# A change to a kernel

A Trainium2 kernel in raw Bass. Each change is traced through the code before it is run; then its result is given, and at the end why.

## The inputs

From the reference program:

~~~python
D_MODEL = 1024
BATCH = 1
SEQ = 512
DEPTH = 2
CHUNK = 64
HEAD_DIM = 64
ROPE_THETA = 10000.0
EPS = 1e-6
NEG = -1e30
SWA_WINDOW = 128
SWA_CHUNKS = SWA_WINDOW // CHUNK
SWA_Q_HEADS = 8
SWA_KV_HEADS = 2
SWA_GROUP = SWA_Q_HEADS // SWA_KV_HEADS
SWA_WIDTH = SWA_Q_HEADS * HEAD_DIM
SWA_KV_WIDTH = SWA_KV_HEADS * HEAD_DIM
SSM_WIDTH = 256
SSM_GROUP_CH = 16
SSM_GROUPS = SSM_WIDTH // SSM_GROUP_CH
SSM_STATE = 64
SSM_DT_MIN = 1e-3
SSM_DT_MAX = 1e-1
FOX_HEADS = 4
FOX_WIDTH = FOX_HEADS * HEAD_DIM
FOX_BLOCK = 128
MIX_WIDTH = SWA_WIDTH + SSM_WIDTH + FOX_WIDTH
D_FF = 2816
IN_SIZES = (SWA_WIDTH, SWA_KV_WIDTH, SWA_KV_WIDTH, SSM_WIDTH, FOX_WIDTH, FOX_WIDTH, FOX_WIDTH, FOX_HEADS)
IN_WIDTH = sum(IN_SIZES)
IN_SPLITS = tuple(int(s) for s in np.cumsum(IN_SIZES)[:-1])
MIX_SPLITS = (SWA_WIDTH, SWA_WIDTH + SSM_WIDTH)
kernel_name = "hymba_swa_s5_fox_macaron_trunk"
~~~

The reference program's inputs, by name, type and shape:

~~~text
x: float32 [1, 512, 1024]
norm_gains: float32 [2, 6, 1024]
ffn1_gate: float32 [2, 1024, 2816]
ffn1_up: float32 [2, 1024, 2816]
ffn1_down: float32 [2, 2816, 1024]
w_in: float32 [2, 1024, 1796]
swa_sinks: float32 [2, 8]
ssm_lambda_re: float32 [2, 16, 64]
ssm_lambda_im: float32 [2, 16, 64]
ssm_log_dt: float32 [2, 16]
ssm_b_re: float32 [2, 16, 64, 16]
ssm_b_im: float32 [2, 16, 64, 16]
ssm_c_re: float32 [2, 16, 16, 64]
ssm_c_im: float32 [2, 16, 16, 64]
ssm_d: float32 [2, 256]
ssm_glu_w: float32 [2, 256, 256]
ssm_glu_b: float32 [2, 256]
fox_f_bias: float32 [2, 4]
mix_norm_gain: float32 [2, 1024]
w_out: float32 [2, 1024, 1024]
ffn2_gate: float32 [2, 1024, 2816]
ffn2_up: float32 [2, 1024, 2816]
ffn2_down: float32 [2, 2816, 1024]
~~~

## The kernel

This version passes the check below. Parts that the changes do not touch are left out, as marked.

~~~python
from contextlib import ExitStack
import numpy as np
import concourse.bass as bass
from concourse import mybir
F32 = mybir.dt.float32
F32R = mybir.dt.float32r
BF16 = mybir.dt.bfloat16
I32 = mybir.dt.int32
ALU = mybir.AluOpType
ACT = mybir.ActivationFunctionType
AX = mybir.AxisListType
P = 128
SEQ = 512
# ... lines 14 to 19 left out
KH = KF // 2
TOK = SEQ // P
HD = 64
SWA_HEADS, FOX_HEADS = 8, 4
SWA_PAIRS, FOX_PAIRS = SWA_HEADS // 2, FOX_HEADS // 2
# ... lines 25 to 29 left out
SCALE = HD ** -0.5
# ... lines 31 to 63 left out
STAGE_GAIN = (0, 2, 4)
# ... lines 65 to 78 left out
N_SWA = SWA_PAIRS * GROUPS_OF_CHUNKS
ITEMS = [("swa", j, None, g, None) for j in range(SWA_PAIRS) for g in range(GROUPS_OF_CHUNKS)]
ITEMS += [("fox", j, 2 * j + a, i, list(range(i + 1))) for j in range(FOX_HEADS // 2) for i in range(TOK) for a in range(2)]
N_ITEMS = len(ITEMS)
N_PAIRS = SWA_PAIRS + FOX_PAIRS
def units_of(m):
    return (m, 1) if m < TILE["fc"] else (m, 2) if m == TILE["fc"] else (m + 1, 1)
def bank_of(m):
    if m in IN_BANK0:
        return 0, IN_BANK0.index(m)
    if m in IN_BANK1:
        return 1, IN_BANK1.index(m)
    return {2: 2, 3: 3, 4: 5, 5: 6, TILE["kc0"]: 7, TILE["qc1"]: 6}[m], None
# ... lines 92 to 105 left out
def ahead(s, i):
    pi = s % 3
    half = pi == 1 and i in (2, 3)
    slot = in_slot(i) if pi == 1 else gu_slot(i, s)
    since = ((6, 3, 4, 5, 6, 7, 7) if pi == 1 else (5, 4, 6, 5, 5, 7) if pi else (2, 4, 4, 5, 6, 6) if s else (2, 4, 3, 4, 4, 3))[i]
    return (s // 3) * U_LAYER + STAGE_UNIT[pi] + i, slot, KD // 2 * (half and i == 3), KD // 2 if half and i == 2 else KD, since
def n_first(s):
    return 5 if s % 3 == 1 else 4
def last_item(pr):
    return (pr + 1) * GROUPS_OF_CHUNKS if pr < SWA_PAIRS else N_SWA + (pr - SWA_PAIRS + 1) * 2 * TOK
# ... lines 116 to 140 left out
def build(nc, x, norm_gains, ffn1_gate, ffn1_up, ffn1_down, w_in, swa_sinks, lam_re, lam_im, log_dt,
# ... lines 142 to 148 left out
    with ExitStack() as ctx:
        def sb(name, shape, dt=F32):
            return ctx.enter_context(nc.sbuf_tensor(name, shape, dt))
        def sem(name):
            return ctx.enter_context(nc.semaphore(name))
        hT = sb("hT", [P, KD, SEQ])
        with ExitStack() as alias:
            hrow = alias.enter_context(nc.sbuf_tensor("hrow", [P, KD, SEQ], F32))
# ... lines 157 to 166 left out
        sig = sb("sig", [P, 2, SEQ])
        full = sb("full", [P, 2, SEQ])
        sq = sb("sq", [P, 2, SEQ])
# ... lines 170 to 179 left out
        sinks = sb("sinks", [P, DEPTH, SWA_PAIRS])
        nsinks = sb("nsinks", [P, DEPTH, SWA_PAIRS])
# ... lines 182 to 188 left out
        rrow = sb("rrow", [P, TOK])
# ... lines 190 to 193 left out
        with ExitStack() as alias:
            alias.enter_context(nc.sbuf_tensor("par_head", [P, 8, SEQ], F32))
            par = alias.enter_context(nc.sbuf_tensor("par", [P, 2, SEQ], F32))
            maskf = alias.enter_context(nc.sbuf_tensor("maskf", [P, K_COS - K_CAUSAL], F32))
            alias.enter_context(nc.sbuf_tensor("par_rest", [P, 12 * SEQ - (K_COS - K_CAUSAL)], F32))
            xrow = alias.enter_context(nc.sbuf_tensor("xrow", [P, KD, SEQ], F32))
        with ExitStack() as setup:
            def at(name, shape):
                return setup.enter_context(nc.sbuf_tensor(name, shape, F32))
# ... lines 203 to 223 left out
        qa = sb("qa", [P, SWA_PAIRS, SEQ])
# ... lines 225 to 237 left out
        va = sb("va", [P, TOK, P])
        vc = sb("vc", [P, FOX_PAIRS, TOK, P])
        vT = sb("vT", [P, SEQ])
        cosr = sb("cosr", [P, 2, SEQ])
# ... lines 242 to 257 left out
        gelu_tiles = [(sig[:, 0, :], sig[:, 1, :]), (rot[:, 0, :], rot[:, 1, :])]
        branch_r = [hst[:, 0, :], hst[:, 1, :], gst[:, 0, :]]
        ps = [ctx.enter_context(nc.psum_tensor(f"ps{b}", [P, SEQ], F32)) for b in range(8)]
# ... lines 261 to 284 left out
        yv = sem("gained_output_ready")
# ... lines 286 to 311 left out
        dve_c = sem("vector_step")
# ... lines 313 to 348 left out
        swp = sem("swapped_halves_ready")
        qk_rdy = sem("rotated_tile_ready")
# ... lines 351 to 381 left out
        s_hcopy = sem("residual_rows_copied")
        s_row = sem("output_rows_transposed")
        s_rowc = sem("output_rows_ready")
        s_out = sem("output_stored")
# ... lines 386 to 395 left out
        def _(sp):
            x_rows = xrow[:, :, :].rearrange("p (t a) n -> p t a n", t=TOK)
            def x_quarter(i):
                sp.dma_start(x_rows[:, :, i // 2, i % 2 * 2 * P:(i % 2 + 1) * 2 * P],
                             x[0].rearrange("(t p) d -> p t d", p=P)[:, :, i * 2 * P:(i + 1) * 2 * P]).then_inc(s_in2[i], 16)
            sp.dma_start(ident[:, :], const[:, K_ID:K_ID + P]).then_inc(s_in, 16)
            x_quarter(0)
            def late_params():
                sp.dma_start(par[R_LRE:R_LRE + 16, 1, 0:P],
                             lam_re.rearrange("l (t g) s -> (l t) (g s)", g=2)).then_inc(s_par, 16)
                sp.dma_start(par[R_LIM:R_LIM + 16, 1, 0:P],
                             lam_im.rearrange("l (t g) s -> (l t) (g s)", g=2)).then_inc(s_par, 16)
                sp.dma_start(par[R_LDT:R_LDT + 16, 1, P:P + 2],
                             log_dt.rearrange("l (t g) -> (l t) g", g=2)).then_inc(s_par, 16)
                sp.dma_start(par[R_B:R_B + 16, 1, 0:P], mix_gain.rearrange("l (k p) -> (l k) p", p=P)).then_inc(s_par, 16)
                sp.dma_start(par[R_B + 16:R_C, 1, 0:P], glu_b.rearrange("l (k p) -> (l k) p", p=P)).then_inc(s_par, 16)
                sp.dma_start(maskf[:, :], const[:, K_CAUSAL:K_COS]).then_inc(s_par, 16)
            def load(n, slot, dst, src):
                sp.wait_ge(w_split, n + 1)
                sp.sem_inc(sp_gate, 1)
                sp.dma_start(dst, src).then_inc(landed[slot], 16)
            def columns(w, l, c0):
                return w[bass.ds(l, 1), :, c0].rearrange("a (k p) f -> p (a k) f", p=P)
            def ffn_loads(l, base_gu, base_down, gate, up, down):
                first = l == 0 and base_gu == U_GU1
                if first:
                    for i in range(4):
                        load(i, i, raw[:, i, 0:KD, :], columns((gate, up)[i % 2], l, slice(i // 2 * P, i // 2 * P + P)))
                        if i == 1:
                            x_quarter(1)
                    x_quarter(2)
                    x_quarter(3)
                    late_params()
                with sp.Fori(1 if first else 0, KF // 2) as j:
                    for i in range(4):
                        load(l * U_LAYER + j * 4 + base_gu + i, i, raw[:, i, 0:KD, :],
                             columns((gate, up)[i % 2], l, bass.ds(j * (2 * P) + (i // 2) * P, P)))
                with sp.Fori(0, KD // 2) as j:
                    for i in range(4):
                        rows = slice((i % 2) * KH * P, (i % 2 + 1) * KH * P)
                        load(l * U_LAYER + j * 4 + base_down + i, i, raw[:, i, :, :],
                             down[bass.ds(l, 1), rows, bass.ds(j * (2 * P) + (i // 2) * P, P)]
                             .rearrange("a (k p) f -> p (a k) f", p=P))
            def mixer_params(l):
                sp.wait_ge(y_used, l * (3 * KD) + KD + 2)
                sp.dma_start(view2(cosr[:, :, :]), const[:, K_COS:K_ALL]).then_inc(m_load, 16)
                sp.dma_start(gluw[:, :, :], glu_w[bass.ds(l, 1)].rearrange("a (k p) n -> p (a k) n", p=P)).then_inc(m_load, 16)
            for l in range(DEPTH):
                ffn_loads(l, U_GU1, U_DOWN1, ffn1_gate, ffn1_up, ffn1_down)
                for m, (_, c0) in enumerate(COLS):
                    u0, nu = units_of(m)
                    nk = KD // nu
                    if u0 == 7:
                        mixer_params(l)
                    for h in range(nu):
                        u = u0 + h
                        load(l * U_LAYER + U_IN + u, u % 4, raw[:, u % 4, 0:nk, :],
                             w_in[bass.ds(l, 1), h * nk * P:(h + 1) * nk * P, c0:c0 + P]
                             .rearrange("a (k p) f -> p (a k) f", p=P))
                with sp.Fori(0, N_OUT // 4) as j:
                    for i in range(4):
# ... lines 457 to 467 stand in the diff
            pe.wait_ge(dve_c, 1)
            for _ in range(SPIN_START):
                pe.matmul(ps[0][:, 0:P], ones[:, :], ones[:, :], start=True, stop=True, skip_group_check=True)
            def turn_x(k):
                if k % 2 == 0:
                    pe.wait_ge(s_in2[k // 2], 16)
                if k >= 4:
                    pe.wait_ge(h_new, k - 3)
                for t in range(TOK):
                    mm = pe.transpose(ps[4 + k % 4][:, t * P:(t + 1) * P],
                                      xrow[:, 2 * t + k // 4, (k % 4) * P:(k % 4 + 1) * P], ident[:, :])
                mm.then_inc(s_xt, 1)
            def turn_params():
                pe.wait_ge(s_set, 1)
                pe.wait_ge(h_new, 7)
                pe.transpose(ps[PARAM_BANK][:, 0:R_C], par[0:R_C, 1, 0:P], ident[0:R_C, 0:R_C]).then_inc(s_set2, 1)
            pe.wait_ge(s_in, 16 * 2)
            pe.transpose(ps[3][:, 0:96], par[0:96, 0, 0:P], ident[0:96, 0:96]).then_inc(s_set2, 1)
            for _ in range(SPIN_X[0]):
                pe.matmul(ps[2][:, 0:P], ones[:, :], ones[:, :], start=True, stop=True, skip_group_check=True)
            for k in range(2):
                turn_x(k)
            for _ in range(SPIN_X[1]):
                pe.matmul(ps[2][:, 0:P], ones[:, :], ones[:, :], start=True, stop=True, skip_group_check=True)
            def three(bank, slot, kw, kx, first, last):
                pe.matmul(bank, w_tile(True, slot, kw), xh[:, kx, :], start=first, stop=False)
                pe.matmul(bank, w_tile(True, slot, kw), xl[:, kx, :], start=False, stop=False)
                return pe.matmul(bank, w_tile(False, slot, kw), xh[:, kx, :], start=False, stop=last)
            def unit_x(n, slot, bank, k0=0, nk=KD, between=None):
                pe.wait_ge(w_split, n + RAW_SLOTS + 1)
                for k in range(nk):
                    if k == 3 and between is not None:
                        between()
                    mm = three(bank, slot, k, k0 + k, k0 + k == 0, k0 + k == KD - 1)
                mm.then_inc(unit_done, 1)
            def first_four(cols, xn, s):
                seen = set()
                order = FIRST if s else FIRST0
                if s:
                    for cols_h in (FIRST_HALF, SECOND_HALF):
                        first = cols_h is FIRST_HALF
                        for k in range(HALVED):
# ... lines 510 to 513 left out
                            for u in ALL4:
                                if u not in seen:
                                    seen.add(u)
# ... lines 517 to 531 left out
                for step, (ks, us_) in enumerate(order):
# ... lines 533 to 537 left out
                    for u in us_:
                        if u not in seen:
                            seen.add(u)
# ... lines 541 to 566 left out
            def post_sum_first(s):
                pe.wait_ge(sq_h0, s + 1)
                pe.matmul(ps[POST_BANK][:, FIRST_HALF], ones[:, :], sq[:, 1, FIRST_HALF], start=False, stop=True,
                          skip_group_check=True).then_inc(post_h0, 1)
            def post_sum_second(s):
                pe.wait_ge(sq_rdy, s * KD + KD)
                pe.matmul(ps[POST_BANK][:, SECOND_HALF], ones[:, :], sq[:, 1, SECOND_HALF], start=False, stop=True,
# ... lines 574 to 665 left out
                        if halves and i >= 2:
                            down_halves(i, slot)
                            continue
                        bank = ps[DOWN[i // 2]][:, :]
                        for k in range(KH):
                            f = (i % 2) * KH + k
                            pe.matmul(bank, wh[:, slot, k, :], Hh[:, f, :], start=(f == 0), stop=False)
                            pe.matmul(bank, wh[:, slot, k, :], Hl[:, f, :], start=False, stop=False)
                            mm = pe.matmul(bank, wl[:, slot, k, :], Hh[:, f, :], start=False, stop=(f == KF - 1))
                        mm.then_inc(unit_done, 1)
                last = l == DEPTH - 1 and f_ffn == 1
                down_pair(0, True)
                if last:
                    residual_rows((0, 1))
                    down_pair(1, False)
                    residual_rows((2, 3))
                with pe.Fori(2 if last else 1, KD // 2 if last else KD // 2 - 1) as j:
                    down_pair(j, False)
                if last:
                    output_rows(l * (3 * KD) + d_base)
                else:
                    down_pair(KD // 2 - 1, False, True)
            def residual_rows(ts):
                pe.wait_ge(h_new, DEPTH * 3 * KD)
                pe.wait_ge(gu_free, DEPTH * 2 * KF + 2)
                for t in ts:
                    if t >= 2:
                        pe.wait_ge(s_hcopy, 2 * t - 2)
                    for half in range(2):
                        for k in range(4):
                            mm = pe.transpose(ps[2 * (t % 2) + half][:, k * P:(k + 1) * P],
                                              hT[:, 4 * half + k, t * P:(t + 1) * P], ident[:, :])
                        mm.then_inc(s_hrow, 1)
            def output_rows(dn):
                def turn_y(t, half):
                    for k in range(4):
# ... lines 702 to 711 stand in the diff
                              start=(t == 0), stop=False, skip_group_check=True)
                pe.wait_ge(sq_rdy, dn + KD)
                for t in range(TOK):
# ... lines 715 to 722 stand in the diff
                turn_y(3, 1)
            def mixer(l):
                base = l * U_LAYER + U_IN
                def bank_free(m):
                    b, place = bank_of(m)
                    if place is not None:
                        pe.wait_ge(proj_free[b], l * len((IN_BANK0, IN_BANK1)[b]) + place + 1)
                def project(m, between=None):
                    b, place = bank_of(m)
                    bank_free(m)
                    u0, nu = units_of(m)
                    for h in range(nu):
                        unit_x(base + u0 + h, in_slot(u0 + h), ps[b][:, :], h * (KD // nu), KD // nu, between)
                def project_part(m, q0, q1):
                    b, place = bank_of(m)
                    u = units_of(m)[0]
                    if q0 == 0:
                        bank_free(m)
                        if m == TILE["kc0"]:
                            pe.wait_ge(y0_rdy, l * 2 + 2)
                        if m == TILE["qc1"]:
                            pe.wait_ge(v_rdy, l * 3 + 2)
                        pe.wait_ge(w_split, base + u + RAW_SLOTS + 1)
                    for k in range(q0 * (KD // 4), q1 * (KD // 4)):
                        mm = three(ps[b][:, :], in_slot(u), k, k, k == 0, k == KD - 1)
                    if q1 == 4:
                        mm.then_inc(unit_done, 1)
                def values(v):
                    pe.wait_ge(vt_rdy, l * 3 + v + 1)
                    for t in range(TOK):
                        mm = pe.transpose(ps[VT_BANK[v]][:, t * P:(t + 1) * P], vT[:, t * P:(t + 1) * P], ident[:, :])
                    mm.then_inc(vt_mm, 1)
                def shifted_values():
                    pe.wait_ge(f_x, l + 1)
                    for t in range(TOK - 1):
                        mm = pe.transpose(ps[VS_BANK][:, t * P:(t + 1) * P], vT[:, CHUNK + t * P:CHUNK + (t + 1) * P], ident[:, :])
                    mm.then_inc(vs_mm, 1)
                def ssm_in():
                    pe.wait_ge(mat_ld, (l + 1) * 16)
                    pe.wait_ge(u_ld, (l + 1) * (16 * CL))
                    pe.wait_ge(qk_rdy, l * (1 + SWA_PAIRS) + 2)
# ... lines 764 to 791 left out
                def scores(n):
# ... lines 793 to 797 left out
                    if kind == "swa":
                        if n == 0:
                            pe.wait_ge(vs_rdy, l + 1)
                        if i == 0:
                            pe.wait_ge(qk_rdy, l * (1 + SWA_PAIRS) + 2 + j)
# ... lines 803 to 830 left out
                def attend(n):
                    kind, j, h, i, keys = ITEMS[n]
                    pe.wait_ge(pt_rdy, l * N_ITEMS + n + (1 if kind == "swa" else 2))
                    pr = j if kind == "swa" else SWA_PAIRS + j
# ... lines 835 to 840 left out
                    if i == 0 and pr >= 2:
                        pe.wait_ge(o_free, l * N_PAIRS + (pr if pr >= SWA_PAIRS else pr - 1))
# ... lines 843 to 866 left out
                def fox_sum(d):
                    pe.wait_ge(b_sq, l * KD + d + 1)
                    pe.matmul(ps[BRANCH[2][0]][:, :], ones[:, :], sq[:, d % 2, :], start=(d == 6), stop=(d == 7)).then_inc(b_mm, 1)
                def glu():
                    pe.wait_ge(y_ld, (l + 1) * 16)
                    pe.wait_ge(o_free, l * N_PAIRS + SWA_PAIRS - 1)
# ... lines 873 to 963 left out
        def _(act):
            act.dma_start(par[0:96, 0, 0:P], norm_gains.rearrange("l g (k p) -> (l g k) p", p=P)).then_inc(s_in, 16)
            act.wait_ge(dve_c, 2)
# ... lines 967 to 973 left out
            def ssm_functions():
# ... lines 975 to 978 left out
                act.activation(ssm[:, 9, :], ssm[:, 7, :], ACT.Sin, scale=0.5).then_inc(s_act0, 1)
# ... lines 980 to 990 left out
            def root(total, width, r, lns, ln_count, done):
                act.activation(r, total, ACT.Ln, bias=eps_t[:, :], scale=1.0 / width).then_inc(lns, 1)
                act.wait_ge(lns, ln_count)
                act.activation(r, r, ACT.Exp, scale=-0.5).then_inc(done, 1)
            def x_half(s, d, cols_h, ready, count, done):
                l, pi = s // 3, s % 3
                act.wait_ge(ready, count)
                act.activation(xh[:, d, cols_h], hT[:, d, cols_h], ACT.Copy,
                               scale=prm[:, bass.ds(l * 48 + STAGE_GAIN[pi] * KD + d, 1)]).then_inc(done, 1)
            def square_half(s, last_unit, which):
# ... lines 1001 to 1006 left out
                act.activation(sq[:, 1, cols_h], ps[b][:, cols_h], ACT.Square).then_inc(sq_rdy if which else sq_h0, 1)
            def post_norm(s):
                if s + 1 == 3 * DEPTH:
                    act.wait_ge(post_sum, s + 1)
                    root(ps[POST_BANK][:, 0:TOK], D_MODEL, rrow[:, :], ln_rdy, s * 2 + 2, post_r)
# ... lines 1012 to 1021 left out
            def square_in(s, d):
# ... lines 1023 to 1026 left out
                act.activation(sq[:, d % 2, :], hT[:, d, :], ACT.Square).then_inc(psq, 1)
            def pre_norm(s):
# ... lines 1029 to 1031 left out
                for d in range(HALVED, KD if s else 0):
                    act.wait_ge(h_new, s * KD + d + 1)
                    act.activation(xh[:, d, :], hT[:, d, :], ACT.Copy,
                                   scale=prm[:, bass.ds(l * 48 + STAGE_GAIN[pi] * KD + d, 1)]).then_inc(x_hi, 1)
# ... lines 1036 to 1053 left out
            def square_out(dn, last_unit, bank):
                act.wait_ge(unit_done, last_unit + SPLIT_SLOTS + 1)
                act.wait_ge(y_used, dn + 1)
                act.activation(sq[:, bank % 2, :], ps[bank][:, :], ACT.Square).then_inc(sq_rdy, 1)
            def ssm_matrix(l, step):
                act.wait_ge(z_mm, l * STEPS + step + 1)
                bank = ps[SET_BANK[step % 2]]
                if step == 0:
                    for h in range(2):
                        r = slice(64 * h, 64 * h + 64)
                        act.activation(cblk[r, :, :, 1 - h, :].rearrange("p r t c -> p (r t) c"),
                                       ident[r, 0:16].unsqueeze(1).to_broadcast([64, 2 * ST, 16]), ACT.Copy,
                                       scale=0.0).then_inc(act_c, 1)
                        for ri in range(2):
                            src = bank[r, ri * 2 * P:(ri + 1) * 2 * P].rearrange("p (t g c) -> p t g c", g=2, c=16)
                            act.activation(cblk[r, ri, :, h, :], src[:, :, h, :], ACT.Copy,
                                           scale=-1.0 if ri else 1.0).then_inc(act_c, 1)
                    for ri in range(2):
                        for h in range(2):
                            r = slice(64 * h, 64 * h + 64)
                            src = bank[r, ri * 2 * P:(ri + 1) * 2 * P].rearrange("p (t g c) -> p t g c", g=2, c=16)
                            last = act.activation(cT[r, ri, :, :], src[:, :, h, :], ACT.Copy, scale=-1.0 if ri else 1.0)
# ... lines 1076 to 1086 left out
            def residual_rows(t):
                for half in range(2):
                    act.wait_ge(s_hrow, 2 * t + half + 1)
                    act.activation(hrow[:, 2 * t + half, :], ps[2 * (t % 2) + half][:, :], ACT.Copy).then_inc(s_hcopy, 1)
            def ffn(l, base_gu, base_down, f_ffn, d_base):
                def silu(fn):
                    act.wait_ge(si_v, fn * 2 + 1)
                    act.activation(sig[:, 1, :], sig[:, 0, :], ACT.Silu).then_inc(si_a, 1)
# ... lines 1095 to 1121 left out
                    return {u + 3 - 4 * j: step for u, step in STEP_UNIT.items()} if f_ffn == 0 else {}
                four(2, steps(2), 2)
                if f_ffn == 0:
                    for j in range(3, SET_J):
                        four(j, steps(j), 0, l + 1 if j == SET_J - 1 else None)
                with act.Fori(3 if f_ffn else SET_J, KF // 2) as j:
                    four(j, {})
                fn = tiles + KF - 1
                def down_pair(j, peeled, rows=()):
                    for i in range(4):
                        n = j * 4 + (l * U_LAYER + base_down + i)
                        split(n, j + (l * U_LAYER + base_down) // 4, i, down_slot(i), KH)
                        if i == 1:
                            for t in rows:
                                residual_rows(t)
                        if peeled and i == 0:
                            silu(fn)
                            function_set(EXP_LN_SET)
                            high(fn, 1, bass.ds(KF - 1, 1))
                        if i % 2 == 1 and not (peeled and i == 1):
                            square_out(j * 2 + (l * (3 * KD) + d_base + i // 2 - 1), n - 2, DOWN[1 - i // 2])
                last = l == DEPTH - 1 and f_ffn == 1
                down_pair(0, True)
                if last:
                    down_pair(1, False, (0, 1))
                    down_pair(2, False, (2, 3))
                with act.Fori(3 if last else 1, KD // 2) as j:
                    down_pair(j, False)
                s = l * 3 + 2 * f_ffn
                if s + 1 < 3 * DEPTH:
                    for i in range(n_first(s + 1)):
                        split_ahead(s + 1, i)
                    square_half(s, l * U_LAYER + base_down + N_DOWN - 1, 0)
                else:
                    square_out(l * (3 * KD) + d_base + KD - 1, l * U_LAYER + base_down + N_DOWN - 1, DOWN[1])
            def mixer(l):
# ... lines 1158 to 1168 stand in the diff
                    dst = va[:, :, :] if v == 0 else vc[:, v - 1, :, :]
                    act.activation(view2(dst), ps[VT_BANK[v]][:, :], ACT.Copy).then_inc(v_rdy, 1)
                    if v == 0:
                        act.wait_ge(vs_mm, l + 1)
                        act.activation(kz[:, 2, 0:(TOK - 1) * P], ps[VS_BANK][:, 0:(TOK - 1) * P], ACT.Copy).then_inc(vs_rdy, 1)
                def forget():
                    r = slice(CUM0, P)
                    act.wait_ge(f_x, l + 1)
                    act.activation(full[r, 0, :], full[r, 1, :], ACT.Abs, bias=fbias[r, bass.ds(l, 1)]).then_inc(f_e, 1)
                    act.wait_ge(f_e, l * 2 + 1)
                    act.activation(full[r, 0, :], full[r, 0, :], ACT.Exp, scale=-1.0).then_inc(f_e, 1)
                    act.wait_ge(f_e, l * 2 + 2)
                    act.activation(full[r, 0, :], full[r, 0, :], ACT.Ln, bias=ones[r, 0:1]).then_inc(f_ln, 1)
                rotated = 0
                for u in range(5, N_AHEAD + 3):
                    if u > 6:
                        split_unit(base + u, in_slot(u))
                    m = u - 3
                    if m > TILE["fc"] and COLS[m][0][:2] in ("ka", "qa"):
                        swap(m, rotated)
                        rotated += 1
                    if m == TILE["fc"] + 2:
                        forget()
                    if m == TILE["va"] + 3:
                        values(0)
                def exps(n):
                    kind, j, h, i, keys = ITEMS[n]
                    act.wait_ge(s_max, l * N_ITEMS + n + 1)
                    b = n % PROBS
                    if kind == "swa":
                        for cc, _ in chunks_of(i):
                            act.activation(prob[:, b, cc * P:(cc + 1) * P], ps[S_BANK[n % 2]][:, cc * P:(cc + 1) * P], ACT.Exp,
                                           bias=stat[:, b, cc:cc + 1], accum_out=stat[:, b, 4 + cc:5 + cc]).then_inc(act_c, 1)
                        act.activation(stat[:, b, 8:12], stat[:, b, 0:4], ACT.Exp, bias=sinks[:, l, j:j + 1]).then_inc(s_exp, 1)
                    else:
                        nk = len(keys) * P
# ... lines 1205 to 1214 left out
                def pair_out(pr):
                    act.wait_ge(pv_mm, l * N_ITEMS + last_item(pr))
                    dst = qa[:, pr, :] if pr < SWA_PAIRS else qf[:, 2 * (pr - SWA_PAIRS), :]
                    act.activation(dst, ps[PV_OF[pr]][:, :], ACT.Copy).then_inc(o_free, 1)
                def square(d):
# ... lines 1220 to 1230 left out
                    act.activation(sq[:, d % 2, :], src, ACT.Square).then_inc(b_sq, 1)
                def sigmoid_of(z, c, done):
                    act.activation(z, z, ACT.Exp, scale=-c).then_inc(gl_a, 1)
# ... lines 1234 to 1236 left out
                    act.activation(z, z, ACT.Exp, scale=-1.0).then_inc(gl_a, 1)
                def gate_step(m, step):
                    z, done = gst[:, m, :], l * 12 + 6
                    if step == 0:
                        act.wait_ge(gl_lg, l * 2 + m + 1)
                        act.activation(z, z, ACT.Exp, scale=-1.0).then_inc(gl_a, 1)
# ... lines 1243 to 1245 left out
                    else:
                        act.wait_ge(gl_a, done + (2, 5)[m])
                        act.activation(z, z, ACT.Exp, scale=-1.0).then_inc(gl_a, 1)
# ... lines 1249 to 1310 left out
            def x_start(k):
                act.wait_ge(s_xt, k + 1)
                act.activation(xh[:, k, :], ps[4 + k % 4][:, :], ACT.Copy, scale=prm[:, k:k + 1]).then_inc(x_hi, 1)
# ... lines 1314 to 1339 left out
        def _(dve):
            V = nc.vector
            steps = [0]
            def link(ins):
                steps[0] += 1
                ins.then_inc(dve_c, 1)
                dve.wait_ge(dve_c, steps[0])
# ... lines 1347 to 1351 left out
            V.memset(ones[:, :], 1.0).then_inc(dve_c, 1)
            V.memset(eps_t[:, :], EPS).then_inc(dve_c, 1)
# ... lines 1354 to 1376 left out
            def ssm_angles():
# ... lines 1378 to 1386 left out
                for c in (C1, C2, C3):
                    link(V.scalar_tensor_tensor(s(TH), s(T1), -c, s(TH), ALU.mult, ALU.add))
# ... lines 1389 to 1391 left out
            def ssm_inverse():
                tt(T1, LR, LR, ALU.mult)
                tt(T2, LI, LI, ALU.mult)
                tt(DEN, T1, T2, ALU.add)
# ... lines 1396 to 1418 left out
            def pre_sum(s, d0=0, d1=KD):
                for d in range(d0, d1):
                    dve.wait_ge(psq, s * KD + d + 1)
                    if d == 1:
                        V.tensor_tensor(acc[:, :], sq[:, 0, :], sq[:, 1, :], ALU.add).then_inc(sq_sum, 1)
                    elif d:
                        dve.wait_ge(sq_sum, s * (KD - 1) + d - 1)
                        V.tensor_tensor(acc[:, :], acc[:, :], sq[:, d % 2, :], ALU.add).then_inc(sq_sum, 1)
            def out_last(l, dn, y, d, half, bank, which):
                dve.wait_ge(sq_rdy, dn + 1)
                V.tensor_scalar(y, ps[bank][:, :], prm[:, bass.ds(l * 48 + which * KD + d, 1)], half,
                                ALU.mult, ALU.mult).then_inc(yv, 1)
                dve.wait_ge(yv, dn + 1)
                dve.sem_inc(y_used, 1)
            def out_tile(l, dn, y, d, half, bank, which, first):
                dve.wait_ge(sq_rdy, dn + 1)
                V.tensor_scalar(y, ps[bank][:, :], prm[:, bass.ds(l * 48 + which * KD + d, 1)], half,
                                ALU.mult, ALU.mult).then_inc(yv, 1)
                if first:
                    V.tensor_copy(acc[:, :], sq[:, bank % 2, :]).then_inc(y_used, 1)
                else:
                    dve.wait_ge(y_used, dn + 2)
                    V.tensor_tensor(acc[:, :], acc[:, :], sq[:, bank % 2, :], ALU.add).then_inc(y_used, 1)
            def out_half(s, y, half, gain, which):
# ... lines 1443 to 1447 left out
                V.tensor_scalar(y(KD - 1, cols_h), ps[b][:, cols_h], prm[:, bass.ds(s // 3 * 48 + gain * KD + KD - 1, 1)], half,
                                ALU.mult, ALU.mult).then_inc(yv if which else yv_h0, 1)
            def post_norm(s, y, half, gain):
                def norm_half0(d):
                    V.tensor_tensor(y(d, FIRST_HALF), y(d, FIRST_HALF), rstd[:, FIRST_HALF], ALU.mult).then_inc(yn_h0, 1)
                    dve.wait_ge(yn_h0, s * HALVED + d + 1)
                    V.tensor_tensor(hT[:, d, FIRST_HALF], hT[:, d, FIRST_HALF], y(d, FIRST_HALF), ALU.add).then_inc(h_new0, 1)
                def norm(d):
# ... lines 1456 to 1458 left out
                    V.tensor_tensor(hT[:, d, cols_h], hT[:, d, cols_h], y(d, cols_h), ALU.add).then_inc(h_new, 1)
# ... lines 1460 to 1465 left out
                dve.wait_ge(yv, s * KD + KD - 1)
# ... lines 1467 to 1472 left out
                out_half(s, y, half, gain, 1)
                dve.wait_ge(yv, s * KD + KD)
# ... lines 1475 to 1483 left out
            def ffn(l, base_gu, base_down, f_ffn, d_base, post_gain):
                def silu(fn, b, between, late=None):
                    V.tensor_tensor(sig[:, 0, :], ps[2 * b][:, :], rstd[:, :], ALU.mult).then_inc(si_v, 1)
                    between()
                    dve.wait_ge(si_a, fn + 1)
                    V.tensor_tensor(sig[:, 1, :], sig[:, 1, :], rstd[:, :], ALU.mult).then_inc(si_v, 1)
                    if late is not None:
                        late()
                def times_up(fn, fb, b, n_up):
                    dve.wait_ge(unit_done, n_up + SPLIT_SLOTS + 1)
                    dve.wait_ge(si_v, fn * 2 + 2)
                    V.tensor_tensor(full[:, fb, :], ps[2 * b + 1][:, :], sig[:, 1, :], ALU.mult).then_inc(h_full, 1)
# ... lines 1496 to 1523 left out
                def powers_step(k):
# ... lines 1525 to 1534 left out
                    step = (lambda: V.tensor_tensor(a, c_i, p_i, ALU.mult), lambda: V.tensor_tensor(b, c_i, p_r, ALU.mult),
                            lambda: V.tensor_tensor(o_r, c_r, p_r, ALU.mult), lambda: V.tensor_tensor(o_i, c_r, p_i, ALU.mult),
                            lambda: V.tensor_tensor(o_r, o_r, a, ALU.subtract if k < 6 else ALU.add),
                            lambda: V.tensor_tensor(o_i, o_i, b, ALU.add) if k < 6 else V.tensor_tensor(o_i, b, o_i, ALU.subtract))
# ... lines 1539 to 1566 left out
                fn = tiles + KF - 1
                def down_pair(j, peeled):
                    for i in range(4):
                        n = j * 4 + (l * U_LAYER + base_down + i)
                        low(n, i, down_slot(i), KH)
                        if peeled and i == 0:
                            dve.wait_ge(unit_done, l * U_LAYER + base_gu + N_GU - 2 + SPLIT_SLOTS + 1)
                            silu(fn, gu_pair(KF - 1), lambda: low_h(fn - 1, 0, bass.ds(KF - 2, 1)))
                            times_up(fn, 1, gu_pair(KF - 1), l * U_LAYER + base_gu + N_GU - 1)
                            low_h(fn, 1, bass.ds(KF - 1, 1))
                        if i % 2 == 1 and not (peeled and i == 1):
                            d = j * 2 + (i // 2 - 1)
                            out_tile(l, d + (l * (3 * KD) + d_base),
                                     yF[:, bass.ds(d, 1), :].rearrange("p a n -> p (a n)"), d, 0.5,
                                     DOWN[1 - i // 2], post_gain, peeled)
                down_pair(0, True)
                with dve.Fori(1, KD // 2) as j:
                    down_pair(j, False)
                s = l * 3 + 2 * f_ffn
                if s + 1 < 3 * DEPTH:
                    for i in range(n_first(s + 1)):
                        low_ahead(s + 1, i)
                    out_half(s, lambda d, c: yF[:, d, c], 0.5, post_gain, 0)
                else:
                    out_last(l, l * (3 * KD) + d_base + KD - 1, yF[:, KD - 1, :], KD - 1, 0.5, DOWN[1], post_gain)
            def mixer(l):
                base = l * U_LAYER + U_IN
                mlink = link
                def complete(m):
                    u0, nu = units_of(m)
                    dve.wait_ge(unit_done, base + u0 + nu - 1 + SPLIT_SLOTS + 1)
                def free(m, done=None, count=0):
                    if bank_of(m)[1] is not None:
                        if done is not None:
                            dve.wait_ge(done, count)
# ... lines 1602 to 1616 stand in the diff
                                    ps[bank_of(m)[0]][:, :].rearrange("p (c j) -> p c j", j=CL),
                                    rstd[:, :].rearrange("p (c j) -> p c j", j=CL), ALU.mult).then_inc(us_rdy, 1)
                    free(m, us_rdy, l * 2 + m + 1)
                def value_columns(m, v):
                    complete(m)
                    if v:
                        dve.wait_ge(vt_mm, l * 3 + v)
                        dve.wait_ge(vs_mm, l + 1)
                    V.tensor_tensor(vT[:, :], ps[bank_of(m)[0]][:, :], rstd[:, :], ALU.mult).then_inc(vt_rdy, 1)
                    free(m, vt_rdy, l * 3 + v + 1)
                def fox_tile(m, order):
                    complete(m)
                    name = COLS[m][0]
                    dst, scale = (qf, SCALE) if name[0] == "q" else (kf, 1.0)
                    if name == "kc0":
                        dve.wait_ge(o_mm, l + 1)
                        dve.wait_ge(sy_mm, l + 1)
                    for a in range(2):
                        rows = slice(HD * a, HD * a + HD)
                        V.scalar_tensor_tensor(dst[0:HD, 2 * int(name[2]) + a, :], ps[bank_of(m)[0]][rows, :], scale,
                                               rstd[rows, :], ALU.mult, ALU.mult).then_inc(fox_rdy if a else dve_c, 1)
                    steps[0] += 1
                    free(m, fox_rdy, l * 4 + order + 1)
                def forget(m):
                    r = slice(CUM0, P)
                    complete(m)
                    mlink(V.tensor_tensor(full[r, 1, :], ps[bank_of(m)[0]][r, :], rstd[r, :], ALU.mult))
                    free(m)
                    dve.sem_inc(f_x, 1)
                def forget_sum():
                    r = slice(CUM0, P)
                    dve.wait_ge(f_ln, l + 1)
                    mlink(V.tensor_scalar(full[r, 1, :], full[r, 1, :], fbias[r, bass.ds(l, 1)], 0.0,
                                          ALU.add, ALU.min))
                    mlink(V.tensor_tensor(full[r, 1, :], full[r, 1, :], full[r, 0, :], ALU.subtract))
                    mlink(V.tensor_tensor_scan(full[r, 0, :], ones[r, 0:1].to_broadcast([32, SEQ]), full[r, 1, :], 0.0,
                                               ALU.mult, ALU.add))
                    mlink(V.tensor_scalar(full[r, 1, :], full[r, 0, :], -1.0, None, ALU.mult))
                    dve.sem_inc(cum_rdy, 1)
                def ssm_turn():
# ... lines 1657 to 1662 left out
                    V.tensor_tensor(rot[:, 0, :], rot[:, 0, :], rot[:, 1, :], ALU.add).then_inc(rot_rdy, 1)
                    V.tensor_tensor(rot[:, 2, :], rot[:, 2, :], rot[:, 3, :], ALU.subtract).then_inc(rot_rdy, 1)
                def ssm_scan():
                    dve.wait_ge(rot_rdy, l * 6 + 6)
                    for ri in range(2):
                        V.tensor_tensor_scan(gst[:, ri, :], dec[:, :, :].rearrange("p t c -> p (t c)"),
                                             rot[:, 2 * ri, :], 0.0, ALU.mult, ALU.add).then_inc(sc_rdy, 1)
                def maxes(n):
# ... lines 1671 to 1673 left out
                    if kind == "swa":
                        mlink(V.tensor_reduce(stat[:, b, 0:4], ps[S_BANK[n % 2]][:, :].rearrange("p (c k) -> p c k", k=P),
# ... lines 1676 to 1681 left out
                def norms(n):
# ... lines 1683 to 1685 left out
                    if kind == "swa":
                        mlink(V.tensor_tensor(stat[:, b, 4:8], stat[:, b, 4:8], stat[:, b, 8:12], ALU.add))
                        mlink(V.reciprocal(stat[:, b, 4:8], stat[:, b, 4:8]))
# ... lines 1689 to 1691 left out
                    else:
                        nk = len(keys) * P
                        mlink(V.reciprocal(stat[:, b, 2:3], stat[:, b, 2:3]))
# ... lines 1695 to 1715 left out
                for i in range(2):
                    mlink(V.tensor_tensor(cosr[:, i, :], cosr[:, i, :], rstd[:, :], ALU.mult))
# ... lines 1718 to 1742 left out
                for s_ in range(N_ITEMS + LAG_N):
# ... lines 1744 to 1756 left out
                    if s_ in GELU_AT:
# ... lines 1758 to 1760 left out
                        mlink(V.tensor_tensor(a2, y, y, ALU.mult))
                        mlink(V.tensor_scalar(a2, a2, 0.044715, 1.0, ALU.mult, ALU.add))
                        mlink(V.tensor_tensor(z, a2, y, ALU.mult))
# ... lines 1764 to 1769 left out
                    if s_ == GLU_AT + 1:
                        dve.wait_ge(gl_mm, l * 2 + 2)
                        for m in range(2):
                            V.tensor_scalar(gst[:, m, :], ps[GLU_BANK[m]][:, :],
                                            prm[:, bass.ds(R_GLUB + l * 2 + m, 1)], -40.0,
                                            ALU.add, ALU.max).then_inc(gl_lg, 1)
# ... lines 1776 to 1781 left out
                    if s_ in ADD_AT:
                        d = ADD_AT[s_]
                        dve.wait_ge(b_sq, l * KD + d + 1)
                        if d in (1, 5):
                            if d == 5:
                                dve.wait_ge(b_mm, l * 4 + 1)
                            V.tensor_tensor(acc[:, :], sq[:, 0, :], sq[:, 1, :], ALU.add).then_inc(b_add, 1)
                        else:
                            dve.wait_ge(b_add, l * 4 + d - 1)
                            V.tensor_tensor(acc[:, :], acc[:, :], sq[:, d % 2, :], ALU.add).then_inc(b_add, 1)
# ... lines 1792 to 1819 left out
            low_ahead(0, 0)
            low_ahead(0, 1)
            x_keep(0)
            x_rest(2)
            x_rest(3)
            x_keep(1)
            low_ahead(0, 2)
            x_keep(2)
            low_ahead(0, 3)
            x_keep(3)
            x_rest(4)
            x_keep(4)
            pre_sum(0, 0, 2)
            x_rest(5)
            x_keep(5)
            spread()
            pre_sum(0, 2, 3)
            x_rest(6)
            x_keep(6)
            pre_sum(0, 3, 4)
            x_rest(7)
            x_keep(7)
            pre_sum(0, 4, KD)
            low_ahead(0, 4)
            ssm_columns()
            ssm_angles()
            low_ahead(0, 5)
            for l in range(DEPTH):
                ffn(l, U_GU1, U_DOWN1, 0, 0, 1)
                post_norm(l * 3, lambda d, c: yF[:, d, c], 0.5, 1)
                mixer(l)
                post_norm(l * 3 + 1, lambda d, c: yM[:, d, c], 1.0, 3)
                ffn(l, U_GU2, U_DOWN2, 1, 2 * KD, 5)
                if l < DEPTH - 1:
                    post_norm(l * 3 + 2, lambda d, c: yF[:, d, c], 0.5, 5)
# ... lines 1855 to 1861 stand in the diff
        def _(pool):
            G = nc.gpsimd
            def await_(semaphore, value):
                pool.wait_ge(semaphore, value)
                pool.sem_inc(pool_gate, 1)
            (LR, LI, LDT, DT, MAG, TH, KK, RR, SN, SH, CS, ABR, ABI, T1, T2, DEN, ZR, ZI) = range(18)
            pool.memset(fbias[:, :], 0.0).then_inc(pool_c, 1)
            pool.wait_ge(pool_c, 1)
            await_(s_in2[3], 16)
            pool.dma_start(fbias[P - FOX_HEADS:P, :], fox_f_bias.rearrange("l h -> h l"),
                           allow_slow_non_contiguous=True).then_inc(s_small, 16)
            pool.dma_start(sinkr[:, :, :].rearrange("p l h -> p (l h)"),
                           swa_sinks.rearrange("l h -> (l h)").unsqueeze(0).to_broadcast([P, DEPTH * SWA_HEADS]))\
                .then_inc(s_small, 16)
            n = [1]
            def settle(ins):
                n[0] += 1
                ins.then_inc(pool_c, 1)
                await_(pool_c, n[0])
            def times(o, x, y, a, b):
                (o_r, o_i), (x_r, x_i), (y_r, y_i) = o, x, y
                G.tensor_tensor(a, x_i, y_i, ALU.mult)
                G.tensor_tensor(b, x_i, y_r, ALU.mult)
                G.tensor_tensor(o_r, x_r, y_r, ALU.mult)
                settle(G.tensor_tensor(o_i, x_r, y_i, ALU.mult))
                G.tensor_tensor(o_r, o_r, a, ALU.subtract)
                settle(G.tensor_tensor(o_i, o_i, b, ALU.add))
            def square_wk():
                G.tensor_tensor(wk[:, 2:4, :], wk[:, 0:2, :], wk[:, 0:2, :], ALU.mult)
                settle(G.tensor_tensor(wk[:, 4, :], wk[:, 0, :], wk[:, 1, :], ALU.mult))
                G.tensor_tensor(wk[:, 0, :], wk[:, 2, :], wk[:, 3, :], ALU.subtract)
                settle(G.tensor_tensor(wk[:, 1, :], wk[:, 4, :], wk[:, 4, :], ALU.add))
            def wk_wide(w):
                return [wk[:, i, :].unsqueeze(2).to_broadcast([P, ST, w]) for i in range(2)]
            def pair(t, sl):
                return [t[:, ri, :, sl] for ri in range(2)]
            def scratch(w):
                return [ptmp[:, i, 0:ST * w].rearrange("p (t w) -> p t w", w=w) for i in range(2)]
            def ssm_products():
# ... lines 1901 to 1907 left out
                settle(G.tensor_scalar(s(CS), s(T1), -2.0, 1.0, ALU.mult, ALU.add))
                tt(ABR, MAG, CS, ALU.mult)
                tt(ABI, MAG, SN, ALU.mult)
                settle(G.tensor_scalar(s(ABR), s(ABR), -1.0, None, ALU.add))
                tt(T1, ABR, LR, ALU.mult)
                tt(T2, ABI, LI, ALU.mult)
                tt(T1, T1, T2, ALU.add)
# ... lines 1915 to 1919 left out
            def ssm_setup(l):
# ... lines 1921 to 1980 left out
                settle(G.tensor_tensor(resp[r, :, :], resp[r, :, :], dtmp[r, :, :], ALU.add))
# ... lines 1982 to 1994 left out
            for l in range(DEPTH):
# ... lines 1996 to 2017 left out
                settle(G.tensor_tensor(hst[:, 1, :], hst[:, 1, :], im_c, ALU.add))
# ... lines 2019 to 2078 left out
~~~

## The check

Each version is built for the chip and then run in the instruction-level simulator with its race detector on. The run must end, and the outputs must be finite and agree with the reference within bounds. A version can fail by a data race, a semaphore race, a deadlock, NaN or inf, wrong values, a read of memory that it has not written, or a refusal by the build. The simulator fills memory that was never written with NaN and refuses most reads of bytes that still belong to an earlier tile.

## Change 1, to the kernel above

~~~diff
--- before.py
+++ after.py
@@ -457,11 +457,15 @@
                         load(l * U_LAYER + j * 4 + U_OUT + i, i, raw[:, i, 0:KD, :],
                              columns(w_out, l, bass.ds(j * (4 * P) + i * P, P)))
                 ffn_loads(l, U_GU2, U_DOWN2, ffn2_gate, ffn2_up, ffn2_down)
-            for t in range(TOK):
+            for t in range(TOK - 1):
                 sp.wait_ge(s_rowc, 2 * t + 2)
                 sp.dma_start(out[0, t * P:(t + 1) * P, :],
                              hrow[:, 2 * t:2 * t + 2, :].rearrange("p a n -> p (a n)")).then_inc(s_out, 16)
-            sp.wait_ge(s_out, 16 * TOK)
+            for half in range(2):
+                sp.wait_ge(s_rowc, 2 * TOK - 1 + half)
+                sp.dma_start(out[0, (TOK - 1) * P:TOK * P, half * SEQ:(half + 1) * SEQ],
+                             hrow[:, 2 * TOK - 2 + half, :]).then_inc(s_out, 16)
+            sp.wait_ge(s_out, 16 * (TOK + 1))
         @block.tensor
         def _(pe):
             pe.sem_inc(unit_done, SPLIT_SLOTS)
@@ -702,10 +706,6 @@
                         mm = pe.transpose(ps[ROW_BANK[t][half]][:, k * P:(k + 1) * P],
                                           yF[:, 4 * half + k, t * P:(t + 1) * P], ident[:, :])
                     mm.then_inc(s_row, 1)
-                pe.wait_ge(s_hcopy, 2 * TOK)
-                pe.wait_ge(yv, dn + 4)
-                for t in range(3):
-                    turn_y(t, 0)
                 pe.wait_ge(y_used, dn + KD + 1)
                 for t in range(TOK):
                     pe.matmul(ps[POST_BANK][:, t:t + 1], acc[:, t * P:(t + 1) * P], ones[:, 0:1],
@@ -715,8 +715,13 @@
                     mm = pe.matmul(ps[POST_BANK][:, t:t + 1], sq[:, 1, t * P:(t + 1) * P], ones[:, 0:1],
                                    start=False, stop=True, skip_group_check=True)
                 mm.then_inc(post_sum, 1)
+                pe.wait_ge(s_hcopy, 2 * TOK)
+                pe.wait_ge(yv, dn + 4)
+                turn_y(0, 0)
                 pe.wait_ge(y_used, dn + KD + 2)
-                for t in range(3):
+                turn_y(0, 1)
+                for t in range(1, 3):
+                    turn_y(t, 0)
                     turn_y(t, 1)
                 turn_y(3, 0)
                 pe.wait_ge(post_r, 3 * DEPTH)
@@ -1158,11 +1163,11 @@
                 base = l * U_LAYER + U_IN
                 def swap(m, r):
                     act.wait_ge(unit_done, base + units_of(m)[0] + SPLIT_SLOTS + 1)
-                    if r:
-                        act.wait_ge(qk_rdy, l * (1 + SWA_PAIRS) + r)
+                    if r > 1:
+                        act.wait_ge(qk_rdy, l * (1 + SWA_PAIRS) + r - 1)
                     for q in range(4):
                         o = 32 * (q ^ 1)
-                        act.activation(sig[o:o + 32, 1, :], ps[bank_of(m)[0]][32 * q:32 * q + 32, :],
+                        act.activation((sig, sq)[r % 2][o:o + 32, 1, :], ps[bank_of(m)[0]][32 * q:32 * q + 32, :],
                                        ACT.Copy).then_inc(swp if q == 3 else act_c, 1)
                 def values(v):
                     act.wait_ge(vt_mm, l * 3 + v + 1)
@@ -1602,15 +1607,18 @@
                         dve.sem_inc(proj_free[bank_of(m)[0]], 1)
                 def rotate(m, r, scale, outs):
                     dve.wait_ge(swp, l * (1 + SWA_PAIRS) + r + 1)
+                    if r:
+                        dve.wait_ge(qk_rdy, l * (1 + SWA_PAIRS) + r)
                     mlink(V.scalar_tensor_tensor(sig[:, 0, :], ps[bank_of(m)[0]][:, :], scale, cosr[:, 0, :],
                                                  ALU.mult, ALU.mult))
                     free(m)
-                    mlink(V.scalar_tensor_tensor(sig[:, 1, :], sig[:, 1, :], scale, cosr[:, 1, :], ALU.mult, ALU.mult))
+                    other = (sig, sq)[r % 2]
+                    mlink(V.scalar_tensor_tensor(other[:, 1, :], other[:, 1, :], scale, cosr[:, 1, :], ALU.mult, ALU.mult))
                     for dst, rows in outs[:-1]:
-                        V.tensor_tensor(dst, sig[rows, 0, :], sig[rows, 1, :], ALU.add).then_inc(dve_c, 1)
+                        V.tensor_tensor(dst, sig[rows, 0, :], other[rows, 1, :], ALU.add).then_inc(dve_c, 1)
                         steps[0] += 1
                     dst, rows = outs[-1]
-                    V.tensor_tensor(dst, sig[rows, 0, :], sig[rows, 1, :], ALU.add).then_inc(qk_rdy, 1)
+                    V.tensor_tensor(dst, sig[rows, 0, :], other[rows, 1, :], ALU.add).then_inc(qk_rdy, 1)
                 def ssm_input(m):
                     complete(m)
                     V.tensor_tensor(us[:, m, :].rearrange("p (j c) -> p c j", j=CL),
@@ -1855,7 +1863,7 @@
             dve.wait_ge(post_r, 3 * DEPTH)
             for t in range(TOK):
                 for half in range(2):
-                    dve.wait_ge(s_row, half * 3 + t + 1 if t < 3 else 7 + half)
+                    dve.wait_ge(s_row, 2 * t + half + 1)
                     V.scalar_tensor_tensor(hrow[:, 2 * t + half, :], ps[ROW_BANK[t][half]][:, :], rrow[:, t:t + 1],
                                            hrow[:, 2 * t + half, :], ALU.mult, ALU.add).then_inc(s_rowc, 1)
         @block.gpsimd
~~~

### Trace

1. Hunks in diff order:
   - Output store on SP: row tile 3 becomes two DMAs of `hrow[:, 6 + half, :]`; `s_rowc` thresholds 7 and 8; final `s_out` wait 80.
   - PE `output_rows`: waits on `s_hcopy` and `yv` and three half-0 transposes leave the front.
   - PE again: these return after `post_sum`, in order (0,0), (0,1), (1,0), (1,1), (2,0), (2,1), (3,0), (3,1). `s_row`, `ROW_BANK`.
   - ACT `swap`: wait lowered by one `qk_rdy` step; odd r writes `sq[:, 1, :]`.
   - DVE `rotate`: new `qk_rdy` wait; odd r reads `sq[:, 1, :]`.
   - DVE final loop: `s_row` threshold becomes `2 * t + half + 1`.

2. SP stores. For t = 0, 1, 2 the waits are 2, 4, 6. Then half 0 waits for 7 and half 1 for 8. DVE writes `hrow[:, 2*t+half, :]` in that order with one `s_rowc` each, so 7 covers index 6 and 8 covers index 7. The destination is rows 384:512, columns 0:512 then 512:1024, each [128, 512], matching the source. Five DMAs give 80, and `16 * (TOK + 1)` is 80. Only the full total is awaited, so completion out of order among DMAs cannot satisfy it early.

3. `s_row` numbering. PE now issues (0,0)→1, (0,1)→2, (1,0)→3, (1,1)→4, (2,0)→5, (2,1)→6, (3,0)→7, (3,1)→8. DVE waits at t=0 for 1, 2; t=1 for 3, 4; t=3 for 7, 8. They match. The Trainium skill states that matmuls complete in program order, so a count names a definite transpose.

4. Does each transpose have its input? With dn = 24 + 16 = 40, `turn_y(0, 0)` reads `yF` 0..3 behind `yv >= 44`. `turn_y(0, 1)` reads 4..7 behind `y_used >= 50`. In `out_tile`, a tile numbered dn waits for `y_used >= dn + 2` before adding, so the count stands two above the number of finished tiles: 49 after tile 6, 50 after `out_last`. `out_last` raises it after `dve.wait_ge(yv, dn + 1)`, here 48, so all eight `yF` tiles are complete. All later transposes stand behind this wait.

5. Removed waits at the front. Which work used them? The post-sum matmuls formerly ran after `s_hcopy >= 8`. They write only `POST_BANK`, whose number is in left-out lines. Could it be one of banks 0..3 that ACT is still copying to `hrow`? The matmuls wait for `y_used >= 49`, which needs `out_tile` of tile 6, which waits for `sq_rdy` of tile 6. ACT issues that square in `down_pair(3)`, after `down_pair(2, False, (2, 3))` made the last copies. ACT is strict FIFO, so the copies were issued ahead of the square; the last copy is separated from it by several splits and waits. The order is carried even for the worst bank number, provided strict FIFO also retires in order.

6. Could a moved transpose destroy the sum that ACT's `root` reads from `POST_BANK`? ROW_BANK[0..2][0] were written before the sum in the old order; had one been `POST_BANK`, the column matmuls would have overwritten its columns 0..3 before DVE read them, so none is. The half-1 banks and (3,0) keep their old place after `post_sum`, and (3,1) still follows `post_r`. The zero region is per bank, so the transposes elsewhere leave the sum alone.

7. DVE reads and writes `hrow` with no printed `s_hcopy` wait of its own. `s_row >= 1` comes from `turn_y(0, 0)`, which still follows `pe.wait_ge(s_hcopy, 2 * TOK)`. All eight residual rows are covered. A cycle? `s_hcopy` depends on the earlier `residual_rows`, `post_sum` on DVE tile 6 and ACT's last square; none of them awaits `s_row`. No cycle.

8. Swap waits, base b = 5l. r=0: none. r=1: none beyond `unit_done`, writes `sq[:,1]`. r=2: `qk_rdy >= b+1`, writes `sig[:,1]`, last read by rotate 0, which raises the count to b+1. r=3: b+2, `sq[:,1]`, last read by rotate 1. r=4: b+3, `sig[:,1]`, last read by rotate 2. Two slots, lag two: correct. Earlier adds in `outs[:-1]` precede the counted add on the same DVE FIFO.

9. `sig[:, 0, :]` is still single. Rotate r+1 would overwrite it while rotate r's last add reads. The added wait `qk_rdy >= b + r` is reached exactly by rotate r-1's final add, already issued, so it neither hangs nor lets the overwrite in early.

10. Data into rotate: `swp >= b + r + 1` may now be exceeded by a swap one ahead. The count is monotone with ACT as its only incrementer, so swap r is finished. The four copies cover partitions 32..63, 0..31, 96..127, 64..95, so all of `sq[:,1]` is written before being read.

11. Bank conflict: swap r+1 on ACT beside rotate r on DVE. If both tiles share a bank, PE projects the later one only after `proj_free`, raised after rotate r's linked PSUM read has completed, and swap awaits `unit_done`. Otherwise they are different banks. Both cases are closed. The DVE instruction reading `sig[rows, 0]` and `other[rows, 1]` keeps equal start partitions.

12. Earlier users of `sq[:,1]` at r=1. Pre-norm's d=7 square sits there, read by DVE `pre_sum` into `acc`. The root over that sum on ACT precedes the mixer, and needs the PE total and hence `acc`. The wait lines inside `pre_norm` are left out, but the data dependence forces them. ACT reaches swap 1 after that.

13. Later users: `square(1)` writes `sq[:,1]`; rotate 3 must have read it. All swaps sit in ACT's loop ahead of `exps`. `square(1)` needs pair 1's output, so its `exps`, so DVE `maxes`. If DVE's rotates precede its item loop, its FIFO closes this. The call sites are left out (1718 to 1756). The tiles printed as late ones, `kc0` and `qc1`, are fox tiles, not rotated ones. Scratch uses of `sq` in other left-out lines cannot be checked.

14. Weighing: counts, thresholds, shapes and orders all close. The riskiest new access is ACT's write of `sq[:, 1, :]` at r=1 and its last read in rotate 3; the first is closed by the pre-norm root, the second by DVE order ahead of `s_max`. The forecast is that this version passes, with residual risk in unprinted users of `sq`.

Verdict before the run: it passes the check (chance of passing: 85 in 100).

### Result

The version passed the check.

## Why change 1 passed

A near version failed with a data race:

~~~text
RaceCondition: Single-core race (core 0)
WRITE(sig) without proper synchronization with prior op READ(sig) which is DVE instruction #280, but this WRITE is only synchronized with DVE instructions through #278.
Prior Instruction I-11083 : DVE TensorTensor out=[dt.float32@kz_set+131072:[[2048, 64], [1, 512]]] in=[dt.float32@sig_set:[[1024, 64], [1, 512]], dt.float32@sig_set+512:[[1024, 64], [1, 512]]] op=AluOpType.add  update:S[vector_step]++1
[cut]
~~~

From that version to this one:

~~~diff
--- before.py
+++ after.py
@@ -1608,4 +1608,6 @@
                 def rotate(m, r, scale, outs):
                     dve.wait_ge(swp, l * (1 + SWA_PAIRS) + r + 1)
+                    if r:
+                        dve.wait_ge(qk_rdy, l * (1 + SWA_PAIRS) + r)
                     mlink(V.scalar_tensor_tensor(sig[:, 0, :], ps[bank_of(m)[0]][:, :], scale, cosr[:, 0, :],
                                                  ALU.mult, ALU.mult))
~~~

The easiest break was `sig[:, 0, :]`. The change gives swapped halves two places, `(sig, sq)[r % 2]`, and lets `swap` run one tile ahead, but this product keeps one place.

In the passing kernel `swap` waited for `qk_rdy` at `l * (1 + SWA_PAIRS) + r`, and `rotate` then waited for `swp`. So rotate r began only after rotate r-1's last add. The lowered `qk_rdy` wait in `swap` loses that: `swp` now proves only rotate r-2.

The replacement is `dve.wait_ge(qk_rdy, l * (1 + SWA_PAIRS) + r)` under `if r:`. The near version lacks it. Its message names I-11083, DVE #280, an add that reads both halves of `sig`, writes `kz` and increments `vector_step`. That fits an `outs[:-1]` add, which raises `steps[0]` without waiting. The later write to `sig` was ordered only through #278, likely the last linked instruction before the adds; the writer is likely the next rotate's `scalar_tensor_tensor` into `sig[:, 0, :]`.

The rule, from the message, is that on DVE same-queue issue order does not protect a read from a later write; a wait or an explicit drain must. The Vector page likewise says DRAIN does not make read-after-write safe, though it does not state this write-after-read case. The wait on the final add was accepted as covering the earlier adds.

The trace in hindsight. Step 9 decided it: it saw that `sig[:, 0, :]` "is still single" and closed it with the added `qk_rdy` wait. It spoke of rotate r's "last add"; the message shows that an earlier, uncounted add is exposed too, and step 8 covers that one by DVE order. The recounts hold: 80 for `s_out`, 44, 49 and 50 in step 4, and b+1, b+2, b+3 in step 8. Steps 5, 12 and 13 leaned on left-out lines: the number of `POST_BANK`, the pre-norm waits and the mixer call sites. The pass settles for the simulator that no unprinted user of `sq` races with the new scratch; the same on a chip is not run.

To carry over. When a wait on one engine is relaxed because one buffer was doubled, list every other buffer that wait guarded through a second semaphore, and find the new wait that covers each one left single, including its readers that carry no awaited count.
